# A change to a kernel

A Trainium2 kernel in Tile. Each change is traced through the code before it is run; then its result is given, and at the end why.

## The inputs

From the reference program:

~~~python
D_MODEL = 1024
BATCH = 1
SEQ = 512
DEPTH = 1
D_POOL = D_MODEL
POOL_GROUPS = 4
POOL_GROUP_DIM = D_POOL // POOL_GROUPS
POOL_WINDOWS = (2, 4, 8, 16)
D_MLSTM = D_MODEL
MLSTM_HEADS = 4
HEAD_DIM = D_MLSTM // MLSTM_HEADS
N_DIRS = 2
CONV_WIDTH = 5
CHUNK = 128
N_BRANCHES = 2
EPS = 1e-6
NEG_INIT = -1e30
SPLIT_SIZES = (D_POOL, D_POOL, D_MLSTM, D_MLSTM, D_MLSTM, D_MLSTM, D_MLSTM,
               2 * N_DIRS * MLSTM_HEADS, D_MODEL, D_MODEL)
D_IN = 2 * D_POOL + 5 * D_MLSTM + 2 * N_DIRS * MLSTM_HEADS + N_BRANCHES * D_MODEL
DEPTH_2 = 2
HEAD_DIM_2 = 64
A_Q_HEADS = 6
A_KV_HEADS = 2
WINDOW = 128
B_HEADS = 6
MOBA_BLOCK = 256
MOBA_TOPK = 3
MOBA_Q_CHUNK = 64
C_HEADS = 12
FOX_Q_BLOCK = 128
MEM_HEADS = 4
MEM_LEN = 256
EVEN_MIX = (A_Q_HEADS + B_HEADS + MEM_HEADS) * HEAD_DIM_2
ODD_MIX = (C_HEADS + MEM_HEADS) * HEAD_DIM_2
EVEN_IN = sum(EVEN_SPLIT)
ODD_IN = sum(ODD_SPLIT)
N_ALIBI = A_Q_HEADS + B_HEADS
NEG = -1e30
SCALE = HEAD_DIM_2 ** -0.5
def setup_inputs(seed=0):
    out = dict(first_inputs(seed))
    for name, value in second_inputs(seed + 1).items():
        if name != "x":
            out[name + "_2"] = value
    return out
def setup_inputs(seed=0):
    import zlib
    import numpy as np
    out = dict(_drawn_inputs(seed))
    spreads = {}
    factors = {'conv_qk_b': 8.0,
     'b_igate': 8.0,
     'e_norm_2': 8.0,
     'e_qk_norm_2': 8.0,
     'e_sinks_2': 5.937,
     'e_mem_norm_2': 8.0,
     'o_norm_2': 8.0,
     'o_qk_norm_2': 8.0,
     'o_mem_norm_2': 8.0}
    for name, (base, spread) in spreads.items():
        noise = np.random.default_rng([zlib.crc32(name.encode()), seed]).standard_normal(out[name].shape)
        drawn = base * np.exp(spread * noise) if base else spread * noise
        out[name] = __import__('jax').numpy.asarray(drawn.astype(out[name].dtype))
    for name, factor in factors.items():
        out[name] = (out[name] * factor).astype(out[name].dtype)
    return out
~~~

## The kernel

This version passes the check below. Parts that the changes do not touch are left out, as marked.

~~~python
from collections import deque
from contextlib import ExitStack
import concourse.bass as bass
import concourse.tile as tile
from concourse import mybir
F32 = mybir.dt.float32
F32R = mybir.dt.float32r
BF16 = mybir.dt.bfloat16
I32 = mybir.dt.int32
AF = mybir.ActivationFunctionType
OP = mybir.AluOpType
AX = mybir.AxisListType
T = 512
NT = 4
DM = 1024
KD = 8
WMAX = 272
EPS = 1e-6
BIG = 1e30
POOL_WINDOWS = (2, 4, 8, 16)
LO, HI = slice(0, 64), slice(64, 128)
def bcast_rows(ap, offset, dims):
    return bass.AP(tensor=ap.tensor, offset=ap.offset + offset, ap=[[0, 128]] + dims)
def blk(j):
    return slice(j * 128, j * 128 + 128)
def pack(sizes):
    where, used = {}, []
    for k, n in sorted(sizes.items(), key=lambda e: -e[1]):
        b = next((b for b, u in enumerate(used) if u + n <= 512), None)
        if b is None:
            b = len(used)
            used.append(0)
        where[k] = (b, used[b])
        used[b] += n
    return where, used
class Net:
    def __init__(self, tc, a, out, stop=None):
        self.tc, self.nc, self.a, self.out, self.stop = tc, tc.nc, a, out, stop
        self.active, self.waiting = [], deque()
        self.splits = iter(())
    def weight_list(self):
        a = self.a
        L = []
        def add(label, *pieces):
            L.append((label, pieces))
        w = a["w_in"][0]
        col = lambda m, c, n=256: m[:, c:c + n]
        add("v0", col(w, 4096), col(w, 7168, 16))
        for h in range(4):
            add(f"q{h}", col(w, 2048 + 256 * h))
            add(f"o{h}", col(w, 5120 + 256 * h))
            add(f"k{h}", col(w, 3072 + 256 * h))
            add(f"z{h}", col(w, 6144 + 256 * h))
            if h:
                add(f"v{h}", col(w, 4096 + 256 * h))
        mix = a["pool_mix_w"][0].rearrange("g c d -> (g c) d")
        u = lambda g: add(f"u{g}", col(w, 256 * g))
        za = lambda g: add(f"za{g}", col(w, 1024 + 256 * g))
        za(0), za(1), u(0), u(1)
        gb = lambda c: add(f"gb{c}", col(w, 8208 + 256 * c))
        pb = lambda c: add(f"pb{c}", col(a["w_proj_mlstm"][0], 256 * c))
        gb(0)
        add("m01", mix[0:512])
        za(2), u(2), za(3), u(3), pb(0)
        add("m23", mix[512:1024])
        for c in range(4):
            if c:
                gb(c), pb(c)
            add(f"ga{c}", col(w, 7184 + 256 * c))
            add(f"pa{c}", col(a["w_proj_pool"][0], 256 * c))
        outs = lambda m: [add(f"out{c}", col(m, 256 * c)) for c in range(4)]
        outs(a["w_out"][0])
        def mem(m):
            add("mk", col(m, 0))
            add("mv", col(m, 256))
        mem(a["e_w_mem_kv_2"][0])
        w = a["e_w_in_2"][0]
        for label, c in (("cm", 1792), ("c0", 0), ("c1", 256), ("c2", 512), ("z0", 2048), ("z1", 2304),
                         ("c4", 1024), ("c5", 1280), ("c3", 768), ("c6", 1536), ("zm", 2816), ("z2", 2560)):
            add(label, col(w, c))
        outs(a["e_w_out_2"][0])
        mem(a["o_w_mem_kv_2"][0])
        w = a["o_w_in_2"][0]
        qk = lambda p: add(f"qk{p}", col(w, 128 * p, 128), col(w, 768 + 128 * p, 128))
        z = lambda label, c: add(label, col(w, 2572 + 256 * c))
        cv = lambda c: add(f"cv{c}", col(w, 1536 + 256 * c))
        add("cm", col(w, 2304, 268))
        cv(0), qk(0), z("z0", 0), qk(1), cv(1), qk(2), z("z1", 1), qk(3), cv(2), qk(4), qk(5)
        z("zm", 3), z("z2", 2)
        outs(a["o_w_out_2"][0])
        self.wlist = L
        self.halves = [(i, h) for i, (_, p) in enumerate(L) for h in range(p[0].shape[0] // 512)]
        self.w32 = {}
        self.dma_i = self.w_i = 0
        self.split_i = -1
    def w_dma(self):
        if self.dma_i == len(self.halves):
            return
        i, h = self.halves[self.dma_i]
        self.dma_i += 1
        t = self.wp.tile([128, 4, WMAX], F32, name="w32", bufs=3)
        c = 0
        for ap in self.wlist[i][1]:
            n = ap.shape[1]
            self.nc.sync.dma_start(t[:, :, c:c + n], ap[h * 512:(h + 1) * 512].rearrange("(k p) c -> p k c", p=128))
            c += n
        self.w32[i, h] = t
    def w_split(self, i, pool=(0, 0, 0, 0)):
        nc = self.nc
        pieces = self.wlist[i][1]
        n = sum(p.shape[1] for p in pieces)
        wh = self.wp.tile([128, KD, WMAX], F32R, name="wh", bufs=2)
        wl = self.wp.tile([128, KD, WMAX], F32R, name="wl", bufs=2)
        self.wt = wh, wl
        for h in range(pieces[0].shape[0] // 512):
            if (i, h) not in self.w32:
                self.w_dma()
            t = self.w32.pop((i, h))
            for q in range(2):
                src = t[:, 2 * q:2 * q + 2, :n]
                s = slice(4 * h + 2 * q, 4 * h + 2 * q + 2)
                nc.scalar.copy(wh[:, s, :n], src)
                (nc.gpsimd if pool[2 * h + q] else nc.vector).tensor_sub(wl[:, s, :n], src, wh[:, s, :n].bitcast(F32))
                if q:
                    self.w_dma()
                yield
    def w(self, label):
        i = self.w_i
        assert self.wlist[i][0] == label, (self.wlist[i][0], label)
        if self.split_i != i:
            self.splits = self.w_split(i)
        for _ in self.splits:
            pass
        r = self.wt
        self.w_i = i + 1
        if i + 1 < len(self.wlist):
            self.split_i = i + 1
            self.splits = self.w_split(i + 1, (0, 1, 0, 1) if self.wlist[i + 1][0] in ("mk", "mv") else (0,) * 4)
        return r
    def tick(self):
        next(self.splits, None)
        if self.waiting and len(self.active) < 3 and (not self.active or self.active[-1][1] >= 4):
            self.active.append([self.waiting.popleft(), 0])
        for ch in list(self.active):
            ch[1] += 1
            try:
                next(ch[0])
            except StopIteration:
                self.active.remove(ch)
    def drain(self):
        while self.active or self.waiting:
            self.tick()
    def chain(self, g):
        self.waiting.append(g)
    def psum(self, tag):
        tag, bufs = ("mm", 3) if tag == "mm" else ("att", 5)
        return self.pp.tile([128, 512], F32, name=tag, tag=tag, bufs=bufs)
    def units_ct(self, w, x, nk=KD, k0=0):
        wh, wl = w
        xh, xl = x
        mm = self.nc.tensor.matmul
        for c in range(2):
            ps = self.psum("mm")
            for k in range(nk):
                if k == nk // 2:
                    self.tick()
                a, b = wh[:, k0 + k, blk(c)], wl[:, k0 + k, blk(c)]
                mm(ps, a, xh[:, k, :], start=(k == 0), stop=False)
                mm(ps, a, xl[:, k, :], start=False, stop=False)
                mm(ps, b, xh[:, k, :], start=False, stop=(k == nk - 1))
            yield c, ps
            self.tick()
    def mm_tc(self, ps, w, x, t, n=256, order=range(KD), first=True, last=True):
        wh, wl = w
        xh, xl = x
        mm = self.nc.tensor.matmul
        for i, k in enumerate(order):
            end = last and i == len(order) - 1
            mm(ps, xh[:, k, blk(t)], wh[:, k, :n], start=(first and i == 0), stop=False, skip_group_check=True)
            mm(ps, xh[:, k, blk(t)], wl[:, k, :n], start=False, stop=False, skip_group_check=True)
            mm(ps, xl[:, k, blk(t)], wh[:, k, :n], start=False, stop=end, skip_group_check=True)
    def units_tc(self, w, x, nt=NT, order=range(KD), before={}, tag="mm"):
        for tp in range(nt // 2):
            ps = self.psum(tag).rearrange("p (a b) -> p a b", a=2)
            for tt in range(2):
                t = 2 * tp + tt
                if t in before:
                    before[t]()
                self.mm_tc(ps[:, tt, :], w, x, t, order=order)
                if not tt:
                    self.tick()
            yield tp, ps
            self.tick()
    def units_t(self, w, x, n=256, order=range(KD), before={}):
        for t in range(NT):
            if t in before:
                before[t]()
            ps = self.psum("att")[:, :n]
            self.mm_tc(ps, w, x, t, n=n, order=order)
            yield t, ps
            self.tick()
    def split(self, h, l, src):
        self.nc.scalar.copy(h, src)
        self.nc.vector.tensor_sub(l, src, h.bitcast(F32))
    def rstd(self, pool, ss, n, cols, name):
        r = pool.tile([128, cols], F32, name=name, bufs=3)
        g = self.nc.gpsimd
        g.tensor_scalar(r, ss, 1.0 / n, EPS, op0=OP.mult, op1=OP.add)
        g.tensor_tensor(r, r, self.mhalf[:, :cols], op=OP.pow)
        return r
    def load_g(self, pool, ap, bufs=1):
        g = pool.tile([128, DM], F32, name="gb", bufs=bufs)
        self.nc.sync.dma_start(g, bcast_rows(ap, 0, [[1, DM]]))
        return g
    def norm_a(self, pool, src, gb):
        nc = self.nc
        ss = pool.tile([128, 1], F32, name="ss", bufs=2)
        self.sumsq(pool, src, ss)
        r = self.rstd(pool, ss, DM, 1, "xr")
        xn = pool.tile([128, DM], F32, name="xn", bufs=2)
        nc.vector.scalar_tensor_tensor(xn, src, r, gb, op0=OP.mult, op1=OP.mult)
        return xn
    def norm_b(self, xn, x, t):
        nc = self.nc
        xh, xl = x
        for hf in range(2):
            ps = self.psum("tp").rearrange("p (a b) -> p a b", a=4)
            for k in range(4):
                nc.tensor.transpose(ps[:, k, :], xn[:, blk(4 * hf + k)], self.ident)
            d = (slice(None), slice(4 * hf, 4 * hf + 4), blk(t))
            self.split(xh[d], xl[d], ps)
    def sumsq(self, pool, src, acc):
        junk = pool.tile([128, 1024], F32, name="junk", bufs=1)
        self.nc.scalar.activation(junk[:, :src.shape[-1]], src, AF.Square, accum_out=acc)
    def consts(self):
        nc, cp = self.nc, self.cp
        self.ident = ident = cp.tile([128, 128], F32, name="ident")
        nc.vector.memset(ident, 1.0)
# ... lines 239 to 242 left out
        self.mhalf = cp.tile([128, 8], F32, name="mhalf")
        nc.vector.memset(self.mhalf, -0.5)
        self.ones = cp.tile([1, 128], F32, name="ones")
        nc.vector.memset(self.ones, 1.0)
        self.identb = cp.tile([128, 128], BF16, name="identb")
        nc.vector.tensor_copy(self.identb, ident)
        self.maskb = cp.tile([128, 128], BF16, name="maskb")
        nc.vector.memset(self.maskb, 0.0)
        nc.gpsimd.affine_select(out=self.maskb, in_=self.maskb, pattern=[[-1, 128]], compare_op=OP.is_ge,
                                fill=BIG, base=0, channel_multiplier=1)
    def param_cols(self, rp):
        nc, a, cp = self.nc, self.a, self.cp
        r1 = rp.tile([128, 128], F32, name="r1")
# ... lines 256 to 260 left out
        r2 = rp.tile([16, 128], F32, name="r2")
# ... lines 262 to 266 left out
        ps = self.psum("tp")
        nc.tensor.transpose(ps[:, 0:128], r1, self.ident)
        nc.tensor.transpose(ps[:, 128:144], r2, self.ident[:16, :16])
        c1 = cp.tile([128, 144], F32, name="c1")
        nc.vector.tensor_copy(c1, ps[:, :144])
        c2 = cp.tile([128, 48], F32, name="c2")
# ... lines 273 to 283 left out
    def layer1(self):
        tc, nc, a = self.tc, self.nc, self.a
        right, st = ExitStack(), ExitStack()
        pool = lambda s, name, **kw: s.enter_context(tc.tile_pool(name=name, bufs=1, reuse_waits="tile", **kw))
        big = lambda p, n: (p.tile([128, KD, T], F32R, name=n + "h"), p.tile([128, KD, T], F32R, name=n + "l"))
        x = big(pool(right, "x1T", side="right"), "x")
        with tc.tile_pool(name="zz", bufs=1, reuse_waits="tile") as zp:
            hp = pool(st, "heads")
            self.vt = (hp.tile([128, NT, 258], F32R, name="vh"), hp.tile([128, NT, 258], F32R, name="vl"))
# ... lines 293 to 295 left out
            self.qpad = [hp.tile([128, T + 4], F32, name=f"qpad{c}") for c in range(2)]
# ... lines 297 to 299 left out
            with tc.tile_pool(name="pre", bufs=1, reuse_waits="tile", side="right") as pre, tc.manual_schedule():
# ... lines 301 to 309 left out
            with tc.tile_pool(name="pool", bufs=1, reuse_waits="tile") as pl:
# ... lines 311 to 326 left out
    def start1(self, pre, hp, x):
        nc, a = self.nc, self.a
        xt = [pre.tile([128, DM], F32, name=f"xt{t}") for t in range(NT)]
        load = lambda t: nc.sync.dma_start(xt[t], a["x"][0, blk(t), :])
        grow = pre.tile([1, DM], F32, name="grow")
        nc.sync.dma_start(grow, a["norm_pre_g"])
# ... lines 333 to 341 left out
        gc = hp.tile([128, NT, 128], F32, name="gcol")
        nc.gpsimd.memset(gc, 0.0)
        self.gwide = [hp.tile([128, 640], F32, name=n, tag=n)[:, :T] for n in ("pH0", "pH1", "pH2", "pH3", "pL0")]
# ... lines 345 to 348 left out
        for hf in range(2):
            nc.tensor.matmul(gps[hf], self.ones, grow[:, 512 * hf:512 * hf + 512], start=True, stop=True)
        ss = pre.tile([128, NT, 2], F32, name="ss")
        junk = pre.tile([128, DM], F32, name="junk")
        half = lambda hf: slice(512 * hf, 512 * hf + 512)
        xn, pt, ps = {}, {}, {}
        def square(t):
            if t == 0:
                nc.scalar.activation(junk[:, half(0)], xt[t][:, half(0)], AF.Square, accum_out=ss[:, t, 0:1])
                nc.vector.tensor_tensor_reduce(out=junk[:, half(1)], in0=xt[t][:, half(1)], in1=xt[t][:, half(1)],
                                               op0=OP.mult, op1=OP.add, scale=1.0, scalar=0.0,
                                               accum_out=ss[:, t, 1:2])
                nc.gpsimd.tensor_tensor(ss[:, t, 0:1], ss[:, t, 0:1], ss[:, t, 1:2], op=OP.add)
            else:
                nc.scalar.activation(junk, xt[t], AF.Square, accum_out=ss[:, t, 0:1])
        def norm(t):
            r = self.rstd(pre, ss[:, t, 0:1], DM, 1, "xr")
            xn[t] = pre.tile([128, DM], F32, name="xn", bufs=2)
            for hf in range(2):
                nc.vector.scalar_tensor_tensor(xn[t][:, half(hf)], xt[t][:, half(hf)], r, gps[hf],
                                               op0=OP.mult, op1=OP.mult)
        def turn(t):
            for hf in range(2):
                pt[t, hf] = self.psum("tp").rearrange("p (a b) -> p a b", a=4)
                for k in range(4):
                    nc.tensor.transpose(pt[t, hf][:, k, :], xn[t][:, blk(4 * hf + k)], self.ident)
        def xsplit(t, hf):
            d = (slice(None), slice(4 * hf, 4 * hf + 4), blk(t))
            self.split(x[0][d], x[1][d], pt[t, hf])
        def mm(t, k0, k1):
            if not k0:
                ps[t] = self.psum("mm")[:, :272]
            self.mm_tc(ps[t], w, x, t, n=272, order=range(k0, k1), first=not k0, last=k1 == KD)
        def evac(t):
            p = ps[t]
            self.split(self.vt[0][:, t, :256], self.vt[1][:, t, :256], p[:, :256])
            nc.vector.tensor_copy(gc[:, t, :].rearrange("p (k d h) -> p k d h", k=2, d=2)[:, :, :, 0:4],
                                  p[:, 256:272].rearrange("p (d k h) -> p k d h", d=2, k=2))
        square(0)
        norm(0)
        turn(0)
        self.split_i, self.splits = 0, self.w_split(0, (0, 0, 0, 1))
        next(self.splits)
        square(1)
        xsplit(0, 0)
        next(self.splits)
        xsplit(0, 1)
        w = self.wt
        norm(1)
        mm(0, 0, 4)
        turn(1)
        next(self.splits)
        next(self.splits)
        assert self.w("v0") is w
        mm(0, 4, 8)
        square(2)
        for hf in range(2):
            xsplit(1, hf)
        norm(2)
        for t in range(1, NT):
            mm(t, 0, 2)
            evac(t - 1)
            self.tick()
            if t + 1 < NT:
# ... lines 413 to 417 left out
                if t + 2 < NT:
                    norm(t + 2)
            else:
                self.chain(prm)
            mm(t, 2, 8)
        evac(NT - 1)
        self.tick()
        self.chain(self.gates(hp, gc))
    def gates(self, hp, gc):
        nc, a = self.nc, self.a
        gbias = hp.tile([128, 1], F32, name="gbias")
# ... lines 429 to 433 left out
        ps = self.psum("tp")
        for t in range(NT):
            nc.tensor.transpose(ps[:, blk(t)], gc[:, t, :], self.ident)
        g, e, ls, F, M = self.gwide
        nc.vector.tensor_scalar_add(g, ps, gbias)
# ... lines 439 to 442 left out
        nc.vector.scalar_tensor_tensor(ls[LO], f, 0.0, e[HI], op0=OP.min, op1=OP.subtract)
        fw, bw = slice(0, 4), slice(32, 36)
        rev = lambda t: t[bw, ::-1]
        nc.vector.tensor_tensor_scan(F[fw], e[fw], ls[fw], 0.0, op0=OP.mult, op1=OP.add)
# ... lines 447 to 457 left out
        ps = self.psum("tp").rearrange("p (a b c) -> p a b c", a=2, b=4)
        for t in range(NT):
            nc.tensor.transpose(ps[:, 0, t, :], g[LO, blk(t)], self.ident[:64, :64])
            nc.tensor.transpose(ps[:, 1, t, :], F[LO, blk(t)], self.ident[:64, :64])
        cc = hp.tile([128, 2, 4, 64], F32, name="ccol")
        nc.vector.tensor_copy(cc, ps)
        self.ccol = lambda i, d, h: cc[:, 0, i, 32 * d + h:32 * d + h + 1]
        self.encol = lambda i, d, h: cc[:, 1, i, 32 * d + h:32 * d + h + 1]
    def conv_silu(self, hp, ps, ch, dst, c):
        nc = self.nc
        qp = self.qpad[c]
        nc.scalar.copy(qp[:, 2:T + 2], ps)
        acc = hp.tile([128, T], F32, name="acc", bufs=2)
        nc.scalar.activation(acc, ps, AF.Identity, scale=self.conv_w(2, ch), bias=self.conv_b(ch))
        for j in (0, 1, 3, 4):
            nc.vector.scalar_tensor_tensor(acc, qp[:, j:j + T], self.conv_w(j, ch), acc, op0=OP.mult, op1=OP.add)
        th = qp[:, 2:T + 2]
        nc.scalar.activation(th, acc, AF.Tanh, scale=0.5)
        nc.vector.scalar_tensor_tensor(acc, th, 1.0, acc, op0=OP.add, op1=OP.mult)
        self.split(dst[0][:, c, :], dst[1][:, c, :], acc)
    def head_units(self, hp, h, x, yb):
        nc = self.nc
        pair = lambda n: (hp.tile([128, 2, T], F32R, name=n + "h"), hp.tile([128, 2, T], F32R, name=n + "l"))
        q, k = pair("q"), pair("k")
        for c, ps in self.units_ct(self.w(f"q{h}"), x):
            self.conv_silu(hp, ps, 2 * h + c, q, c)
        G = hp.tile([128, NT, 256], F32, name="G", bufs=2)
        for tp, ps in self.units_tc(self.w(f"o{h}"), x):
            nc.scalar.activation(G[:, 2 * tp:2 * tp + 2, :], ps, AF.Tanh, scale=0.5)
        for c, ps in self.units_ct(self.w(f"k{h}"), x):
            self.conv_silu(hp, ps, 8 + 2 * h + c, k, c)
        for tp, ps in self.units_tc(self.w(f"z{h}"), x):
            s = slice(2 * tp, 2 * tp + 2)
            tz = hp.tile([128, 2, 256], F32, name="tz", bufs=1)
            nc.scalar.activation(tz, ps, AF.Tanh, scale=0.5)
# ... lines 493 to 495 left out
        if h:
            for tp, ps in self.units_tc(self.w(f"v{h}"), x):
                s = slice(2 * tp, 2 * tp + 2)
                self.split(self.vt[0][:, s, :256], self.vt[1][:, s, :256], ps)
    def mlstm(self, hp, h, q, k, G, yb):
        nc = self.nc
        mm = nc.tensor.matmul
        vh, vl = self.vt
        mb = hp.tile([128, 2, T], F32, name="mb", bufs=1)
        nc.sync.dma_start(mb, bcast_rows(self.mscr, h * T, [[32 * T, 2], [1, T]]))
        pH, pL = [], []
        for i in range(NT):
            ps = self.psum("att")
            for kt in range(2):
                mm(ps, k[0][:, kt, blk(i)], q[0][:, kt, :], start=(kt == 0), stop=False)
                mm(ps, k[0][:, kt, blk(i)], q[1][:, kt, :], start=False, stop=False)
                mm(ps, k[1][:, kt, blk(i)], q[0][:, kt, :], start=False, stop=(kt == 1))
            nf, nb = T - 128 * i, 128 * (i + 1)
            dd = hp.tile([128, 640], F32, name="dd", bufs=2)
# ... lines 515 to 522 left out
            h_ = hp.tile([128, 640], F32R, name=f"pH{i}")
            l_ = hp.tile([128, 640], F32R, name=f"pL{i}")
# ... lines 525 to 530 left out
        for j in range(NT):
            po = []
            for d in range(2):
                p = self.psum("att")
                ii = range(j + 1) if d == 0 else range(j, NT)
                for i in ii:
                    c = 128 * (j - i) if d == 0 else T - 128 * i + 128 * j
                    cs = slice(c, c + 128)
                    mm(p[:, :258], pH[i][:, cs], vh[:, i, :], start=(i == ii[0]), stop=False)
                    mm(p[:, :258], pH[i][:, cs], vl[:, i, :], start=False, stop=False)
                    mm(p[:, :258], pL[i][:, cs], vh[:, i, :], start=False, stop=(i == ii[-1]))
                po.append(p)
            with self.tc.high_priority(offset=150):
                dn = hp.tile([128, 2], F32, name="dn", bufs=2)
# ... lines 545 to 549 left out
                hb = hp.tile([128, 256], F32, name="hb", bufs=4)
# ... lines 551 to 553 left out
                ss = hp.tile([128, 1], F32, name="hss", bufs=2)
                sq = hp.tile([128, 256], F32, name="hsq", bufs=1)
# ... lines 556 to 563 left out
        for j in range(NT):
            for c in range(2):
                nc.tensor.transpose(pt[c][:, blk(j)], hbs[j][:, blk(c)], self.ident)
            if j % 2:
                yield
# ... lines 569 to 573 left out
    def za_units(self, zp, g, x):
        nc = self.nc
        zz = zp.tile([128, 2, T], F32, name="zz", bufs=2)
        for c, ps in self.units_ct(self.w(f"za{g}"), x):
            nc.scalar.activation(zz[:, c, :], ps, AF.Tanh, scale=0.5)
            nc.vector.scalar_tensor_tensor(zz[:, c, :], zz[:, c, :], 1.0, ps, op0=OP.add, op1=OP.mult)
        return zz
    def u_units(self, pl, g, x):
        nc = self.nc
        w = POOL_WINDOWS[g]
        r = (pl.tile([128, 2, T], F32R, name="plh", bufs=2), pl.tile([128, 2, T], F32R, name="pll", bufs=2))
        for c, ps in self.units_ct(self.w(f"u{g}"), x):
            u = pl.tile([128, 544], F32, name="u", bufs=2)
# ... lines 587 to 589 left out
            s = pl.tile([128, 544], F32, name="s1", bufs=2)
            nc.vector.tensor_add(s[:, 1:544], u[:, 0:543], u[:, 1:544])
            lo, hi, step = 1, 544, 1
            while 2 * step < w:
                n = pl.tile([128, 544], F32, name="s2", bufs=2)
# ... lines 595 to 602 left out
    def mix_units(self, w, g, pooled, zz, ya):
        nc = self.nc
        for c, ps in self.units_ct(w, pooled, nk=2, k0=2 * (g % 2)):
            z, ct = zz[:, c, :], 2 * g + c
            nc.vector.scalar_tensor_tensor(z, ps, self.pool_s(ct), z, op0=OP.mult, op1=OP.mult)
            self.split(ya[0][:, ct, :], ya[1][:, ct, :], z)
    def pool_path(self, pl, zp, mp, zz, x, ya, yb):
        nc = self.nc
        self.edge = edge = pl.tile([128, 4, 16], F32, name="edge")
# ... lines 612 to 630 left out
    def gate_units(self, mp, br, c, x):
        th = mp.tile([128, 2, T], F32, name="mth", bufs=2)
        for e, ps in self.units_ct(self.w(f"g{'ab'[br]}{c}"), x):
            self.nc.scalar.activation(th[:, e, :], ps, AF.Tanh, scale=0.5, bias=self.merge_b(br, 2 * c + e))
        return th
    def proj_units(self, th, br, c, y):
        for e, ps in self.units_ct(self.w(f"p{'ab'[br]}{c}"), y):
            self.nc.vector.scalar_tensor_tensor(th[:, e, :], th[:, e, :], 1.0, ps, op0=OP.add, op1=OP.mult)
        return th
    def merge_half(self, mp, br, c, x, y):
        return self.proj_units(self.gate_units(mp, br, c, x), br, c, y)
    def out1(self, pool, scr):
        nc, a = self.nc, self.a
        gb = self.load_g(pool, a["norm_post_g"], bufs=3)
        X = [pool.tile([128, DM], F32, name=f"X{t}") for t in range(NT)]
        ssp = pool.tile([128, NT, 4], F32, name="ssp")
        def evac(c, t, ps):
            cs = slice(256 * c, 256 * c + 256)
            nc.vector.tensor_mul(X[t][:, cs], ps, gb[:, cs])
            self.sumsq(pool, ps, ssp[:, t, c:c + 1])
        self.out_start(self.mg, (0, 1, 2, 3, 4, 5))
        self.out_units(evac, self.mg, (6, 7))
        self.gb = self.load_g(pool, a["e_norm_2"], bufs=3)
        self.xn = {}
        for t, ps in self.units_t(self.w("out3"), self.mg):
            evac(3, t, ps)
            ss = pool.tile([128, 1], F32, name="oss", bufs=2)
            nc.vector.reduce_sum(ss, ssp[:, t, :], axis=AX.X)
            r = self.rstd(pool, ss, DM, 1, "or")
            xr = pool.tile([128, DM], F32, name="xres", bufs=2)
            nc.sync.dma_start(xr, a["x"][0, blk(t), :])
            nc.vector.scalar_tensor_tensor(X[t], X[t], r, xr, op0=OP.mult, op1=OP.add)
            nc.sync.dma_start(scr[blk(t), :], X[t])
            if t < 2:
                self.xn[t] = self.norm_a(pool, X[t], self.gb)
        return X
    def mem_prep(self, pool, g):
        nc = self.nc
        self.memT = m = (pool.tile([128, KD, 256], F32R, name="memh"), pool.tile([128, KD, 256], F32R, name="meml"))
        gb = self.load_g(pool, g, bufs=3)
        def load(t):
            mt = pool.tile([128, DM], F32, name="memx", bufs=1)
            nc.sync.dma_start(mt, self.a["mem_2"][0, blk(t), :])
            return mt
        mt = load(0)
        for t in range(2):
            for _ in range(2 if t else 5):
                yield
            xn = self.norm_a(pool, mt, gb)
            if not t:
                mt = load(1)
            for _ in range(3):
                yield
            self.norm_b(xn, m, t)
    def boundary(self, pool, X, x):
        nc = self.nc
        m = self.memT
        w = self.w("mk")
        for _, ps in self.units_tc(w, m, nt=2):
            self.mem_kn = self.head_norm(ps)
        def turn(t):
            self.norm_b(self.xn.pop(t), x, t)
            if t + 2 < NT:
                self.xn[t + 2] = self.norm_a(pool, X[t + 2], self.gb)
        w = self.w("mv")
        for _, ps in self.units_tc(w, m, nt=2, before={1: lambda: turn(0)}):
            self.mem_v = self.memp.tile([128, 2, 256], F32, name="memv")
            nc.scalar.copy(self.mem_v, ps)
        turn(1)
        return {1: lambda: turn(2), 2: lambda: turn(3)}
    def head_norm(self, ps):
        na, w = ps.shape[1:]
        qn = self.hn.tile([128, 2, w], F32, name=f"qn{w}", bufs=4)
        self.head_norm_to(qn[:, :na, :], ps)
        return qn
    def head_norm_to(self, qn, ps):
        nc, pool = self.nc, self.hn
        na, w = ps.shape[1:]
        nh = w // 64
        n = na * nh
        sq = pool.tile([128, 2, 256], F32, name="sq", bufs=1)
        nc.scalar.activation(sq[:, :na, :w], ps, AF.Square)
        ss = pool.tile([128, 8], F32, name="qss", bufs=2)
        heads = lambda t: t.rearrange("p a (h d) -> p a h d", d=64)
        nc.vector.reduce_sum(ss[:, :n].rearrange("p (a h) -> p a h", a=na), heads(sq[:, :na, :w]), axis=AX.X)
        r = self.rstd(pool, ss[:, :n], 64, n, f"qr{n}")
        nc.vector.tensor_tensor(heads(qn), heads(ps),
                                r.rearrange("p (a h) -> p a h", a=na)[:, :, :, None].to_broadcast([128, na, nh, 64]),
                                op=OP.mult)
    def q_stack(self, pool, pt, g, rows=(LO, HI)):
        nc = self.nc
        r = []
        for e, src in enumerate((LO, HI)):
            hi = rows[e]
            lo = HI if hi == LO else LO
            q = pool.tile([128, T], F32R, name="qe" if e == 0 else "qo", bufs=2)
            nc.scalar.activation(q[hi], pt[src], AF.Copy, scale=g[src])
            nc.vector.scalar_tensor_tensor(q[lo], pt[src], g[src], q[hi].bitcast(F32), op0=OP.mult, op1=OP.subtract)
            r.append(q)
        return r
    def k_stack(self, pool, pt, g, nm, n=T, bufs=1):
        nc = self.nc
        ke = pool.tile([128, n], F32R, name=f"ke{nm}", bufs=bufs)
        ko = pool.tile([128, n], F32R, name=f"ko{nm}", bufs=bufs)
        kl = pool.tile([128, n], F32R, name=f"kl{nm}", bufs=bufs)
        nc.scalar.activation(ke[LO], pt[LO], AF.Copy, scale=g[LO])
        nc.scalar.activation(ko[HI], pt[HI], AF.Copy, scale=g[HI])
        nc.vector.scalar_tensor_tensor(kl[LO], pt[LO], g[LO], ke[LO].bitcast(F32), op0=OP.mult, op1=OP.subtract)
        nc.vector.scalar_tensor_tensor(kl[HI], pt[HI], g[HI], ko[HI].bitcast(F32), op0=OP.mult, op1=OP.subtract)
        nc.vector.tensor_copy(ke[HI], ke[LO].bitcast(F32))
        nc.vector.tensor_copy(ko[LO], ko[HI].bitcast(F32))
        return ke, ko, kl
    def pair_t(self, qn, c0, nt=NT):
        pt = self.psum("tp")
        for t in range(nt):
            self.nc.tensor.transpose(pt[:, blk(t)], qn[t // 2][:, t % 2, c0:c0 + 128], self.ident)
        return pt[:, :nt * 128]
    def scores(self, ps, q, k, kl, rows, t, s0, s1, last=True):
        mm = self.nc.tensor.matmul
        mm(ps, q[:, blk(t)], k[:, s0:s1], start=True, stop=False)
        mm(ps, q[rows, blk(t)], kl[rows, s0:s1], start=False, stop=last)
    def attend(self, pool, prep, done, span, v, bias=None, sink=None, fox=False):
        nc = self.nc
        mm = nc.tensor.matmul
        yield
        qk = prep()
        yield
        yield
        spans = [span(j) for j in range(NT)]
        width = {j: s1 - s0 for j, (s0, s1) in enumerate(spans)}
        bank, used = pack(width)
        off = {j: sum(width[i] for i in range(j)) for j in range(NT)}
        tot = sum(width.values())
        ni = max(s1 for _, s1 in spans) // 128
        js = {i: [j for j in range(NT) if spans[j][0] <= i * 128 < spans[j][1]] for i in range(ni)}
        tbank, tused = pack({i: 128 * len(js[i]) for i in js})
        tbase = [sum(tused[:b]) for b in range(len(tused))]
        P = {}
        for hh in range(2):
            q, k, kl, rows = qk[hh]
            ps = [self.psum("att") for _ in used]
            view = {j: ps[bank[j][0]][:, bank[j][1]:bank[j][1] + width[j]] for j in range(NT)}
            for j in range(NT):
                self.scores(view[j], q, k, kl, rows, j, *spans[j], last=not fox)
                if fox:
                    mm(view[j][:, width[j] - 128:], self.identb, self.maskb, start=False, stop=True)
            mn = pool.tile([128, NT], F32, name="mn", bufs=3)
            rs = pool.tile([128, NT], F32, name="rs", bufs=3)
            p = pool.tile([128, 1280], F32, name="p", bufs=3)
            pj = lambda j: p[:, off[j]:off[j] + width[j]]
            if bias is None:
                for b in range(len(used)):
                    j0 = [j for j in range(NT) if bank[j][0] == b]
                    nc.vector.tensor_reduce(mn[:, j0[0]:j0[-1] + 1],
                                            ps[b][:, :used[b]].rearrange("p (a b) -> p a b", a=len(j0)),
                                            axis=AX.X, op=OP.min)
            else:
                bf = bias(hh)
            for j in range(NT):
                src = view[j]
                if bias is not None:
                    nc.vector.tensor_tensor_reduce(out=pj(j), in0=src, in1=bf(j), op0=OP.add, op1=OP.min,
                                                   scale=1.0, scalar=3e38 if sink is None else sink[hh][0],
                                                   accum_out=mn[:, j:j + 1])
                    src = pj(j)
                nc.scalar.activation(pj(j), src, AF.Exp, scale=-1.0, bias=mn[:, j:j + 1], accum_out=rs[:, j:j + 1])
            if sink is not None:
                es = pool.tile([128, NT], F32, name="es", bufs=2)
                nc.scalar.activation(es, mn, AF.Exp, bias=sink[hh][1])
                nc.vector.tensor_add(rs, rs, es)
            nc.vector.reciprocal(rs, rs)
            for j in range(NT):
                nc.vector.tensor_scalar_mul(pj(j), pj(j), rs[:, j:j + 1])
            P[hh] = p
            yield
        yield
        PT = {}
        for hh in range(2):
            p = P[hh]
            pt = pool.tile([128, 1280], F32, name="PT", bufs=2)
            for b in range(len(tused)):
                ps = self.psum("tp")
                for i in js:
                    if tbank[i][0] == b:
                        for n, j in enumerate(js[i]):
                            c = off[j] + i * 128 - spans[j][0]
                            o = tbank[i][1] + 128 * n
                            nc.tensor.transpose(ps[:, o:o + 128], p[:, c:c + 128], self.ident)
                dst, src = pt[:, tbase[b]:tbase[b] + tused[b]], ps[:, :tused[b]]
                if b % 2:
                    nc.vector.tensor_copy(dst, src)
                else:
                    nc.scalar.copy(dst, src)
            PT[hh] = pt
            yield
        yield
        out = self.psum("att")
        for i in js:
            c = slice(js[i][0] * 128, js[i][-1] * 128 + 128)
            o = tbase[tbank[i][0]] + tbank[i][1]
            for hh in range(2):
                mm(out[64 * hh:64 * hh + 64, c], v(hh, i), PT[hh][:, o:o + 128 * len(js[i])],
                   start=(i == 0), stop=(i == ni - 1), skip_group_check=True)
        done(out)
    def z_units(self, label, x):
        nc = self.nc
        for e, ps in self.units_ct(self.w(label), x):
            z = self.yp.tile([128, T], F32, name="zs", bufs=6)
            nc.scalar.activation(z, ps, AF.Tanh, scale=0.5)
            nc.vector.scalar_tensor_tensor(z, z, 1.0, ps, op0=OP.add, op1=OP.mult)
            yield e, z
    def gate_y(self, out, z, i):
        self.nc.vector.scalar_tensor_tensor(z, out, 0.5, z, op0=OP.mult, op1=OP.mult)
        self.split(self.y[0][:, i, :], self.y[1][:, i, :], z)
    def result(self, i):
        def done(out):
            if i in self.Z:
                self.gate_y(out, self.Z.pop(i), i)
            else:
                r = self.yp.tile([128, T], F32, name="zs", bufs=6)
                self.nc.scalar.copy(r, out)
                self.R[i] = r
        return done
    def gates_z(self, label, i, x):
        for e, z in self.z_units(label, x):
            if i + e in self.R:
                self.gate_y(self.R.pop(i + e), z, i + e)
            else:
                self.Z[i + e] = z
    def mem_pair(self, pool, p, cm, kg, qg):
        def prep():
            k = self.k_stack(self.memp, self.pair_t([self.mem_kn], 128 * p, nt=2), self.gain(kg), f"m{p}", 256)
            q = self.q_stack(pool, self.pair_t(cm, 128 * p), self.qgain(qg))
            return [(q[hh], k[hh], k[2], (LO, HI)[hh]) for hh in range(2)]
        return self.attend(pool, prep, self.result(6 + p), lambda j: (0, 256),
                           lambda hh, i: self.mem_v[:, i, (2 * p + hh) * 64:(2 * p + hh) * 64 + 64])
    def qk_units(self, label, x):
        return [self.head_norm(ps) for _, ps in self.units_tc(self.w(label), x)]
    def layer2(self, pool, x, cm):
        nc, a = self.nc, self.a
        slope = [2.0 ** (-8.0 * (h + 1) / 12) for h in range(12)]
        base = pool.tile([128, T], F32, name="base")
        bi = pool.tile([128, 1280], I32, name="p", bufs=3)[:, :T]
        nc.gpsimd.iota(bi, pattern=[[-1, T]], base=384, channel_multiplier=1)
        nc.vector.tensor_copy(base, bi)
        nc.gpsimd.affine_select(out=base, in_=base, pattern=[[-1, T]], compare_op=OP.is_ge, fill=BIG,
                                base=384, channel_multiplier=1)
        bw = pool.tile([128, 256], F32, name="bw")
        nc.gpsimd.affine_select(out=bw, in_=base[:, 256:512], pattern=[[1, 256]], compare_op=OP.is_gt, fill=BIG,
                                base=0, channel_multiplier=-1)
        sk = pool.tile([128, 2, 6], F32, name="sk")
        nc.sync.dma_start(sk[:, 1, :], bcast_rows(a["e_sinks_2"], 0, [[1, 6]]))
        nc.vector.tensor_scalar_mul(sk[:, 0, :], sk[:, 1, :], -1.0)
        def table(h):
            t = pool.tile([128, T], F32, name="tab", bufs=1)
            if h < 6:
                nc.vector.tensor_scalar_mul(t[:, 256:512], bw, slope[h])
                return lambda j: t[:, 384:512] if j == 0 else t[:, 256:512]
            nc.vector.tensor_scalar_mul(t, base, slope[h])
            return lambda j: t[:, 384 - 128 * j:512]
        vt = lambda: pool.tile([128, NT, 128], F32, name="av", bufs=3)
# ... lines 892 to 896 left out
        for tp, ps in self.units_tc(self.w("c2"), x):
# ... lines 898 to 900 left out
        def swa(p):
            def prep():
                if p == 0:
                    kv.extend(self.k_stack(pool, self.pair_t(c1, 128), self.gain(1), "b", bufs=2))
                kvh = [(2 * p + hh) // 3 for hh in range(2)]
                rows = [(LO, HI)[n] for n in kvh]
                q = self.q_stack(pool, self.pair_t(*((c0, 128 * p) if p < 2 else (c1, 0))), self.qgain(0), rows)
                return [(q[hh], kv[kvh[hh]], kv[2], rows[hh]) for hh in range(2)]
            sink = [(sk[:, 0, h:h + 1], sk[:, 1, h:h + 1]) for h in (2 * p, 2 * p + 1)]
            return self.attend(pool, prep, self.result(p), lambda j: (max(0, j - 1) * 128, j * 128 + 128),
                               lambda hh, i: av[:, i, (2 * p + hh) // 3 * 64:(2 * p + hh) // 3 * 64 + 64],
                               bias=lambda hh: table(2 * p + hh), sink=sink)
        def moba(p, qc, kc, bv):
            def prep():
                q = self.q_stack(pool, self.pair_t(*qc), self.qgain(2))
                k = self.k_stack(pool, self.pair_t(*kc), self.gain(3), "b", bufs=2)
                return [(q[hh], k[hh], k[2], (LO, HI)[hh]) for hh in range(2)]
            return self.attend(pool, prep, self.result(3 + p), lambda j: (0, j * 128 + 128),
                               lambda hh, i: bv[:, i, hh * 64:hh * 64 + 64], bias=lambda hh: table(6 + 2 * p + hh))
# ... lines 920 to 925 left out
        for tp, ps in self.units_tc(self.w("c5"), x):
# ... lines 927 to 931 left out
        for tp, ps in self.units_tc(self.w("c6"), x):
            for p in range(2):
                nc.scalar.copy(bv[1 + p][:, 2 * tp:2 * tp + 2, :], ps[:, :, blk(p)])
        self.chain(moba(1, (c3, 0), (c4, 128), bv[1]))
        self.chain(moba(2, (c3, 128), (c5, 0), bv[2]))
# ... lines 937 to 940 left out
    def fox_gates(self, pool, cfc):
        nc, a = self.nc, self.a
        fb = pool.tile([128, 1], F32, name="fb")
# ... lines 944 to 946 left out
        ps = self.psum("tp")
        for t in range(NT):
            nc.tensor.transpose(ps[0:12, blk(t)], cfc[:, t, :], self.ident)
        w = pool.tile([128, 1280], F32, name="p", bufs=3)
        f, e = w[0:12, 0:512], w[0:12, 512:1024]
        cs = pool.tile([128, 1280], F32, name="p", bufs=3)[0:12, :512]
# ... lines 953 to 961 left out
    def layer3(self, pool, x, cm, cfc):
# ... lines 963 to 967 left out
        def cv(c):
            ts = [pool.tile([128, NT, 128], F32, name="cv", bufs=3) for _ in range(2)]
            for tp, ps in self.units_tc(self.w(f"cv{c}"), x):
                for e in range(2):
                    nc.scalar.copy(ts[e][:, 2 * tp:2 * tp + 2, :], ps[:, :, blk(e)])
            cvs[2 * c], cvs[2 * c + 1] = ts
        def fox(p):
            c = self.qk_units(f"qk{p}", x)
            cb = pool.tile([128, 2, T], F32, name="cb", bufs=2)
            nc.sync.dma_start(cb, bcast_rows(self.cscr, 2 * p * T, [[T, 2], [1, T]]))
            def prep():
                q = self.q_stack(pool, self.pair_t(c, 0), self.qgain(6))
                k = self.k_stack(pool, self.pair_t(c, 128), self.gain(7), "c", bufs=2)
                return [(q[hh], k[hh], k[2], (LO, HI)[hh]) for hh in range(2)]
            self.chain(self.attend(pool, prep, self.result(p), lambda j: (0, j * 128 + 128),
                                   lambda hh, i: cvs[p][:, i, hh * 64:hh * 64 + 64],
                                   bias=lambda hh: (lambda j: cb[:, hh, 0:128 * j + 128]), fox=True))
        cv(0), fox(0)
        self.gates_z("z0", 0, x)
        fox(1), cv(1), fox(2)
        self.gates_z("z1", 2, x)
        fox(3), cv(2), fox(4), fox(5)
        self.gates_z("zm", 6, x)
        self.gates_z("z2", 4, x)
        self.out_start(self.y, (0, 1, 2, 3, 6, 7))
        self.drain()
    def out_res(self, X, scr_in, dst, after=None):
        nc = self.nc
        for t in range(NT):
            nc.sync.dma_start(X[t], scr_in[blk(t), :])
        def evac(c, t, ps):
            cs = slice(256 * c, 256 * c + 256)
            nc.vector.tensor_add(X[t][:, cs], X[t][:, cs], ps)
            nc.sync.dma_start(dst[blk(t), cs], X[t][:, cs])
        self.out_units(evac, self.y, (4, 5))
        for t, ps in self.units_t(self.w("out3"), self.y):
# ... lines 1004 to 1006 left out
    def out_start(self, y, order):
        w = self.w("out0")
        ps = [self.psum("att").rearrange("p (a b) -> p a b", a=2) for _ in range(2)]
        for t in range(NT):
            self.mm_tc(ps[t // 2][:, t % 2, :], w, y, t, order=order, first=(t % 2 == 0), last=False)
            self.tick()
        self.out0 = w, ps
    def out_units(self, evac, y, order):
        w, ps = self.out0
        for tp in range(2):
            for tt in range(2):
                self.mm_tc(ps[tp][:, tt, :], w, y, 2 * tp + tt, order=order, first=False)
            self.tick()
            for tt in range(2):
                evac(0, 2 * tp + tt, ps[tp][:, tt, :])
        for c in range(1, 3):
            for tp, ps in self.units_tc(self.w(f"out{c}"), y):
                for tt in range(2):
                    evac(c, 2 * tp + tt, ps[:, tt, :])
    def build(self):
        with ExitStack() as top:
            self.top = top
            top.enter_context(self.tc.manual_schedule(engines={mybir.EngineType.PE}))
            self.body()
    def body(self):
        tc, nc, a = self.tc, self.nc, self.a
        pool = lambda name, **kw: self.top.enter_context(tc.tile_pool(name=name, bufs=1, reuse_waits="tile", **kw))
        scope = lambda name: tc.tile_pool(name=name, bufs=1, reuse_waits="tile")
# ... lines 1035 to 1042 left out
        xT = lambda: (xp.tile([128, KD, T], F32R, name="xh"), xp.tile([128, KD, T], F32R, name="xl"))
        with scope("out1") as pl:
            self.chain(self.mem_prep(pl, a["e_mem_norm_2"]))
            X = self.out1(pl, scr[0])
            self.drain()
            if self.stop == 1:
                self.dump(X)
            else:
                x = xT()
                turns = self.boundary(pl, X, x)
# ... lines 1053 to 1058 left out
        yt = lambda: (self.yp.tile([128, KD, T], F32R, name="yh"), self.yp.tile([128, KD, T], F32R, name="yl"))
# ... lines 1060 to 1063 left out
        with scope("out2") as pl:
            self.chain(self.mem_prep(pl, a["o_mem_norm_2"]))
            X = [pl.tile([128, DM], F32, name=f"X{t}") for t in range(NT)]
            self.xn, self.gb = {}, self.load_g(pl, a["o_norm_2"], bufs=3)
            def after(t):
                if t < 2:
                    self.xn[t] = self.norm_a(pl, X[t], self.gb)
# ... lines 1071 to 1077 left out
            cfc = self.hn.tile([128, NT, 12], F32, name="cfc")
            cm = []
            for t, ps in self.units_t(w, x, n=268, before=turns):
                nc.vector.tensor_copy(cfc[:, t, :], ps[:, 0:12])
                if t % 2 == 0:
                    cm.append(self.hn.tile([128, 2, 256], F32, name="qn256", bufs=4))
# ... lines 1084 to 1087 left out
        with scope("out3") as pl:
            self.out_res([pl.tile([128, DM], F32, name=f"X{t}") for t in range(NT)], scr[1], self.out[0])
    def dump(self, X):
        for t in range(NT):
            self.nc.sync.dma_start(self.out[0, blk(t), :], X[t])
_INS = ["x", "norm_pre_g", "w_in", "conv_qk_w", "conv_qk_b", "b_igate", "b_fgate", "pool_mix_w", "pool_scale",
        "mlstm_norm_g", "w_proj_pool", "w_proj_mlstm", "b_merge", "w_out", "norm_post_g", "mem_2", "e_norm_2",
        "e_w_in_2", "e_qk_norm_2", "e_sinks_2", "e_mem_norm_2", "e_w_mem_kv_2", "e_w_out_2", "o_norm_2", "o_w_in_2",
        "o_qk_norm_2", "o_b_f_2", "o_mem_norm_2", "o_w_mem_kv_2", "o_w_out_2"]
def kernel(**inputs):
    import numpy as np
    import concourse.bacc as bacc
    from concourse.bass_utils import run_bass_kernel_spmd
    nc = bacc.Bacc("TRN2", target_bir_lowering=False, num_devices=1)
    arrays, aps = {}, {}
    for name in _INS:
        arr = np.ascontiguousarray(inputs[name])
        arrays[f"in_{name}_dram"] = arr
        aps[name] = nc.dram_tensor(f"in_{name}_dram", arr.shape, mybir.dt.from_np(arr.dtype), kind="ExternalInput").ap()
    out = nc.dram_tensor("out_0_dram", (1, T, DM), F32, kind="ExternalOutput").ap()
# ... lines 1108 to 1112 left out
~~~

## The check

Each version is built for the chip and then run in the instruction-level simulator with its race detector on. The run must end, and the outputs must be finite and agree with the reference within bounds. A version can fail by a data race, a semaphore race, a deadlock, NaN or inf, wrong values, a read of memory that it has not written, or a refusal by the build. The simulator fills memory that was never written with NaN and refuses most reads of bytes that still belong to an earlier tile. Tile gives a tile its slot at its first write; tiles of one tag take their slots in the order in which the code first writes them, while other ready work may be reordered; a deadlock over slots is found when the kernel is built.

## Change 1, to the kernel above

~~~diff
--- before.py
+++ after.py
@@ -135,7 +135,7 @@
         self.w_i = i + 1
         if i + 1 < len(self.wlist):
             self.split_i = i + 1
-            self.splits = self.w_split(i + 1, (0, 1, 0, 1) if self.wlist[i + 1][0] in ("mk", "mv") else (0,) * 4)
+            self.splits = self.w_split(i + 1)
         return r
     def tick(self):
         next(self.splits, None)
@@ -745,10 +745,6 @@
         for t in range(nt):
             self.nc.tensor.transpose(pt[:, blk(t)], qn[t // 2][:, t % 2, c0:c0 + 128], self.ident)
         return pt[:, :nt * 128]
-    def scores(self, ps, q, k, kl, rows, t, s0, s1, last=True):
-        mm = self.nc.tensor.matmul
-        mm(ps, q[:, blk(t)], k[:, s0:s1], start=True, stop=False)
-        mm(ps, q[rows, blk(t)], kl[rows, s0:s1], start=False, stop=last)
     def attend(self, pool, prep, done, span, v, bias=None, sink=None, fox=False):
         nc = self.nc
         mm = nc.tensor.matmul
@@ -770,10 +766,16 @@
             q, k, kl, rows = qk[hh]
             ps = [self.psum("att") for _ in used]
             view = {j: ps[bank[j][0]][:, bank[j][1]:bank[j][1] + width[j]] for j in range(NT)}
+            for j in sorted(range(NT), key=lambda j: bank[j]):
+                mm(view[j], q[:, blk(j)], k[:, slice(*spans[j])], start=(bank[j][1] == 0), stop=False,
+                   skip_group_check=True)
+            if fox:
+                for j in range(NT):
+                    mm(view[j][:, width[j] - 128:], self.identb, self.maskb, start=False, stop=False,
+                       skip_group_check=True)
             for j in range(NT):
-                self.scores(view[j], q, k, kl, rows, j, *spans[j], last=not fox)
-                if fox:
-                    mm(view[j][:, width[j] - 128:], self.identb, self.maskb, start=False, stop=True)
+                mm(view[j], q[rows, blk(j)], kl[rows, slice(*spans[j])], start=False, stop=True,
+                   skip_group_check=True)
             mn = pool.tile([128, NT], F32, name="mn", bufs=3)
             rs = pool.tile([128, NT], F32, name="rs", bufs=3)
             p = pool.tile([128, 1280], F32, name="p", bufs=3)
~~~

### Trace

1. The diff, in order.
 - `w()`: the next split is always `self.w_split(i + 1)`, so pool is `(0, 0, 0, 0)` for labels "mk" and "mv" too. It touches tags `w32`, `wh`, `wl` and the engine of half of their subtractions.
 - `scores` is deleted.
 - `attend`, first loop: the high matmuls now run in order of `bank[j]`, with `start=(bank[j][1] == 0)` and `skip_group_check=True`. They touch the tiles in `ps` (PSUM tag `att`, 5 slots).
 - `attend`, fox: the mask matmuls run as their own loop, `stop=False`.
 - `attend`, last loop: the low matmuls, `start=False, stop=True`, in order j = 0..3.

2. `w_split`: `(nc.gpsimd if pool[2 * h + q] else nc.vector).tensor_sub(wl[:, s, :n], src, wh[:, s, :n].bitcast(F32))`. For mk, quarters 1 and 3 move from GpSimd to Vector. For h=0, q=1 the operands are `t[:, 2:4, :256]` and `wh[:, 2:4, :256]`, all SBUF, all from partition 0. The Trainium skill's VectorE page warns of two SBUF inputs starting in different quadrants; both start in quadrant 0. The input `wh` was written by the `nc.scalar.copy` just before it, and Tile orders that read. Every other label already takes this form on Vector, with the same dtypes. No buffer count changes, and `start1` still passes its own tuple. Legal, and the arithmetic is the same fp32 difference.

3. Who else used `scores`? Among printed lines only `attend` did; lines of `body`, `layer2` and `layer3` that might call it are left out, so nothing is claimed for them. New names: `mm` is bound at the top of `attend`, `spans`, `bank`, `width` before the loop, and `slice(*spans[j])` gives `s0:s1` as before.

4. Does each bank get exactly one start, and first? `pack` run by hand, sorted by descending size with ties in key order:
 - memory, widths 256 x 4: j0 (0,0), j1 (0,256), j2 (1,0), j3 (1,256). Issue order j0, j1, j2, j3; starts at j0 and j2.
 - sliding window, widths 128, 256, 256, 256: j1 (0,0), j2 (0,256), j3 (1,0), j0 (1,256). Issue order j1, j2, j3, j0; starts at j1 and j3.
 - causal (moba and fox), widths 128, 256, 384, 512: j3 (0,0), j2 (1,0), then j1 does not fit with 384 and takes (2,0), then j0 fits at (1,384). Issue order j3, j2, j0, j1; starts at j3, j2, j1.
 The offset-0 entry sorts first in each bank, so there is one start per bank and it precedes its neighbours.

5. What does a non-starting first matmul do at a non-zero offset? Take j0 in bank 1 at columns 384:512. By the Trainium skill's PSUM page, a `first_mm` matmul clears the bits of the whole 2 KiB bank on the quadrants it writes. j2 writes `q[:, blk(2)]`, 128 output partitions, so all four quadrants are cleared. It then sets only its columns 0:384. j0 finds clear bits on 384:512 and overwrites, whatever an earlier tenant of the slot left. The same holds for j1 at 256:512 (memory), j2 at 256:512 (window) and j0 at 256:384 (window). Stale data is therefore not added, and no column that is read escapes a write.

6. With several groups open in one bank, can a later start erase a partial sum? That would be the real danger of splitting high and low. After j2 starts bank 1, the remaining writes there are j0 high, the masks and j0/j2 low, all `start=False`. The start of j1 is in bank 2. For memory, j2's start is in bank 1 and cannot touch bank 0. All bits set by the high pass stay set, so the low pass adds everywhere. The early `stop=True` on one view while another of that bank still accumulates has no effect on the chip by that same page. `skip_group_check=True` is on all of them, and `out_start`/`out_units` use the same shape: t=1 with no start beside t=0, ended one after the other.

7. Fox mask: `mm(view[j][:, width[j] - 128:], self.identb, self.maskb, ...)`. For j=3 it covers columns 384:512 of bank 0; for j=0, view columns 0:128, bank columns 384:512; for j=1, 128:256 of bank 2. Those columns were written by the high pass, so bits are set and the mask adds. The sum is now high + mask + low instead of high + low + mask. Where the mask is 0 the value is unchanged; where it is about 1e30 the small term vanishes either way. The following `OP.min` and `exp(-x + min)` send it to 0. Finite and equal within rounding.

8. Row tiles. The low matmuls use `q[rows, ...]`, 64 rows at partition 0 or 64. The PSUM page warns of two row tiles writing one bank at the same time. Within one hh, `rows` is fixed, so the four consecutive low matmuls share one row tile. hh=0 with LO and hh=1 with HI write different PSUM tiles. The high pass uses all 128 rows, which includes the rows of the low pass, so it cannot sit in a disjoint row tile beside it. For the window's p=1, rows are LO then HI across hh, again different tiles. No concurrent pair arises.

9. Slots of `att`. First writes change from banks 1, 2, 0 (j order) to 0, 1, 2 in the causal case. Could this starve? With `out_start` holding two of 5 slots, three remain, and one hh needs three. The next hh's first write needs a release by `tensor_tensor_reduce` reads of the previous hh. Those depend on matmuls already earlier on the PE queue, and no `att` tile of `attend` lives over a `yield`. The demand is the same three tiles, only their first-write order differs. No cycle.

10. Readers: the min reductions and Exp follow the low loop in the code, and they touch `view[j]` or `ps[b][:, :used[b]]`. Tile tracks those overlaps on one tensor, so each waits for the low and mask writes; all of a bank's writes precede its first reader. The bias tables, `p`, `mn` and `rs` are untouched.

11. Weighing: the riskiest access is the high matmul without a start at a non-zero offset, for example j0 at (1,384). It is closed by `sorted(..., key=lambda j: bank[j])` together with `start=(bank[j][1] == 0)`, which puts one full-partition bank clear before it and none after. The engine move in `w_split` is legal and value-preserving. The forecast is a pass, with residual doubt only over unprinted users of `scores`.

Verdict before the run: it passes the check (chance of passing: 95 in 100).

### Result

The version passed the check.

## Why change 1 passed

A near version read memory that it had not written, or went out of bounds:

~~~text
RuntimeError: Attempt to read data for psum tensor att_6929 (id: 230) accessed memory that's potentially conflicting with
  - att_6814 (line 157, 
~~~

From that version to this one:

~~~diff
--- before.py
+++ after.py
@@ -767,5 +767,5 @@
             ps = [self.psum("att") for _ in used]
             view = {j: ps[bank[j][0]][:, bank[j][1]:bank[j][1] + width[j]] for j in range(NT)}
-            for j in range(NT):
+            for j in sorted(range(NT), key=lambda j: bank[j]):
                 mm(view[j], q[:, blk(j)], k[:, slice(*spans[j])], start=(bank[j][1] == 0), stop=False,
                    skip_group_check=True)
~~~

The easiest place to break is a view that shares a bank and has no start of its own. In the causal spans, `pack` gives j3 (0,0), j2 (1,0), j1 (2,0), j0 (1,384). Only offset-0 views get `start=(bank[j][1] == 0)`, so j2 must reach bank 1 before j0. `sorted(range(NT), key=lambda j: bank[j])` issues j3, j2, j0, j1.

The deciding rule is the Trainium skill's PSUM page: a `first_mm` write clears the bits of the whole bank on its quadrants, and a later write without it overwrites where the bit is clear and adds where it is set.

The near version ran j0 first. Its non-starting matmul met bits left by an earlier tenant of the slot, so it had to read old bytes to add. The message reports such a read: `att_6929` reads memory conflicting with `att_6814`. Causal j0, or window j0 at (1,256) before j3 at (1,0), is the likely write; the message does not name it.

On the chip the near order would also let j2's start clear j0's bits, so j0's next write would overwrite its high product (not run). The earlier kernel also ran j0 before j2, but `scores` gave every view `start=True`, and the loop in `attend` finished each view, fox mask included, before the next start.

The trace in hindsight. The forecast was right. Steps 4 to 6 decided it: one start per bank, issued first, and no later start in that bank. The near version's failure bears on exactly that order.

Step 2 is false in "Every other label already takes this form on Vector": `start1` splits "v0" with `self.w_split(0, (0, 0, 0, 1))`, so its last quarter is subtracted on GpSimd. The outcome does not rest on it. The recounted packs, issue orders and mask columns agree with the code.

The pass settles, for the simulator, the doubt over unprinted users of `scores` and the slot question of step 9. Step 3 left the unprinted callers open and guessed at nothing.

To carry over. When matmuls into views that share a PSUM bank and its quadrants are split into passes with one start per bank, list the real issue order for every packing and check that the starting view comes first in its bank and that no start on those quadrants follows while a partial sum there is open.
